# Position of the large-overflow expert fallback within the pipelined expert-pair loop, relative to staging of the next pair's activations

A Trainium2 kernel in Tile, reviewed for correctness before it was run.

## The reference

~~~python
import math
import jax, jax.numpy as jnp
from jax import lax
import numpy as np
D_MODEL = 1024
BATCH = 1
SEQ = 512
DEPTH = 1
D_MIX = D_MODEL
HEAD_DIM = 64
SB_HEADS = 8
SB_WIDTH = SB_HEADS * HEAD_DIM
SG_HEADS = 8
SG_WIDTH = SG_HEADS * HEAD_DIM
D_IN = 3 * SB_WIDTH + 2 * SG_WIDTH
CHUNK = 128
Q_BLOCK = 128
N_GROUPS = 4
EXPERTS_PER_GROUP = 8
TOP_K = 2
D_EXPERT = 512
EPS = 1e-6
kernel_name = "hymba_style_stickbreak_sgmlp_hiermoe"
def rmsnorm(x, g):
    xf = x.astype(jnp.float32)
    y = xf * lax.rsqrt(jnp.mean(xf * xf, axis=-1, keepdims=True) + EPS)
    return (y * g.astype(jnp.float32)).astype(x.dtype)
def stick_breaking_attention(q, k, v):
    B, S, H, Dh = q.shape
    nb = S // Q_BLOCK
    scale = 1.0 / math.sqrt(Dh)
    k = k.transpose(0, 2, 1, 3)
    v = v.transpose(0, 2, 1, 3)
    q_blocks = q.transpose(0, 2, 1, 3).reshape(B, H, nb, Q_BLOCK, Dh).transpose(2, 0, 1, 3, 4)
    key_pos = jnp.arange(S)
    def one_block(args):
        qb, blk = args
        z = jnp.einsum('bhqd,bhkd->bhqk', qb, k).astype(jnp.float32) * scale
        q_pos = blk * Q_BLOCK + jnp.arange(Q_BLOCK)
        mask = key_pos[None, :] < q_pos[:, None]
        log_beta = jax.nn.log_sigmoid(z)
        log_1m_beta = jnp.where(mask, jax.nn.log_sigmoid(-z), 0.0)
        after = lax.cumsum(log_1m_beta, axis=log_1m_beta.ndim - 1, reverse=True) - log_1m_beta
        a = jnp.where(mask, jnp.exp(log_beta + after), 0.0)
        return jnp.einsum('bhqk,bhkd->bhqd', a.astype(v.dtype), v)
    out = lax.map(one_block, (q_blocks, jnp.arange(nb)))
    return out.transpose(1, 0, 3, 2, 4).reshape(B, S, H * Dh)
def chunked_spatial_gating(u, vg, sg_norm_g, w_spatial, b_spatial):
    B, S, _ = u.shape
    nc = S // CHUNK
    u = jax.nn.gelu(u)
    vg = rmsnorm(jax.nn.gelu(vg), sg_norm_g)
    vg = vg.reshape(B, nc, CHUNK, SG_HEADS, HEAD_DIM)
    causal = jnp.tril(jnp.ones((CHUNK, CHUNK), dtype=w_spatial.dtype))
    w_masked = w_spatial * causal[None]
    mixed = jnp.einsum('hts,bcshd->bcthd', w_masked, vg) + b_spatial.T[None, None, :, :, None]
    return u * mixed.reshape(B, S, SG_WIDTH)
def hierarchical_moe(x, w_router_group, b_router_group, w_router_expert, b_router_expert,
                     w_gate, w_up, w_down):
    B, S, D = x.shape
    xt = x.reshape(-1, D)
    n = xt.shape[0]
    g_logits = (xt @ w_router_group).astype(jnp.float32) + b_router_group.astype(jnp.float32)
    g_probs = jax.nn.softmax(g_logits, axis=-1)
    g_idx = jnp.argmax(g_logits, axis=-1)
    g_onehot = jax.nn.one_hot(g_idx, N_GROUPS, dtype=jnp.float32)
    g_weight = jnp.sum(g_probs * g_onehot, axis=-1)
    e_logits_all = jnp.einsum('nd,gde->nge', xt, w_router_expert).astype(jnp.float32) \
        + b_router_expert.astype(jnp.float32)[None]
    e_logits = jnp.sum(e_logits_all * g_onehot[:, :, None], axis=1)
    e_probs = jax.nn.softmax(e_logits, axis=-1)
    top_p, top_i = lax.top_k(e_probs, TOP_K)
    top_p = top_p / jnp.sum(top_p, axis=-1, keepdims=True)
    e_w = jnp.sum(jax.nn.one_hot(top_i, EXPERTS_PER_GROUP, dtype=jnp.float32) * top_p[..., None], axis=1)
    combine = (g_onehot[:, :, None] * (g_weight[:, None] * e_w)[:, None, :]).astype(x.dtype)
    out = jnp.zeros((n, D), dtype=x.dtype)
    for g in range(N_GROUPS):
        h = jax.nn.silu(jnp.einsum('nd,edf->nef', xt, w_gate[g])) * jnp.einsum('nd,edf->nef', xt, w_up[g])
        out = out + jnp.einsum('nef,efd->nd', h * combine[:, g, :, None], w_down[g])
    return out.reshape(B, S, D)
def setup_inputs(seed: int = 0) -> dict:
    key = jax.random.key(seed)
    ks = jax.random.split(key, 20)
    f32 = jnp.float32
    nrm = lambda k, shape, s: jax.random.normal(k, shape, f32) * s
    gain = lambda k, shape: 1.0 + 0.02 * jax.random.normal(k, shape, f32)
    L, G, E = DEPTH, N_GROUPS, EXPERTS_PER_GROUP
    return {
        "x": jax.random.normal(ks[0], (BATCH, SEQ, D_MODEL), f32),
        "attn_norm_g": gain(ks[1], (L, D_MODEL)),
        "w_in": nrm(ks[2], (L, D_MODEL, D_IN), D_MODEL ** -0.5),
        "sg_norm_g": gain(ks[3], (L, SG_WIDTH)),
        "w_spatial": nrm(ks[4], (L, SG_HEADS, CHUNK, CHUNK), CHUNK ** -0.5),
        "b_spatial": gain(ks[5], (L, SG_HEADS, CHUNK)),
        "sb_out_norm_g": gain(ks[6], (L, SB_WIDTH)),
        "sg_out_norm_g": gain(ks[7], (L, SG_WIDTH)),
        "w_out": nrm(ks[8], (L, D_MIX, D_MODEL), D_MIX ** -0.5),
        "ffn_norm_g": gain(ks[9], (L, D_MODEL)),
        "w_router_group": nrm(ks[10], (L, D_MODEL, G), D_MODEL ** -0.5),
        "b_router_group": nrm(ks[11], (L, G), 0.01),
        "w_router_expert": nrm(ks[12], (L, G, D_MODEL, E), D_MODEL ** -0.5),
        "b_router_expert": nrm(ks[13], (L, G, E), 0.01),
        "w_gate": nrm(ks[14], (L, G, E, D_MODEL, D_EXPERT), D_MODEL ** -0.5),
        "w_up": nrm(ks[15], (L, G, E, D_MODEL, D_EXPERT), D_MODEL ** -0.5),
        "w_down": nrm(ks[16], (L, G, E, D_EXPERT, D_MODEL), D_EXPERT ** -0.5),
        "final_norm_g": gain(ks[17], (D_MODEL,)),
    }
def reference(x, attn_norm_g, w_in, sg_norm_g, w_spatial, b_spatial, sb_out_norm_g, sg_out_norm_g,
              w_out, ffn_norm_g, w_router_group, b_router_group, w_router_expert, b_router_expert,
              w_gate, w_up, w_down, final_norm_g):
    B, S, _ = x.shape
    h = x
    for layer in range(DEPTH):
        hn = rmsnorm(h, attn_norm_g[layer])
        proj = hn @ w_in[layer]
        q, k, v, u, vg = jnp.split(proj, [SB_WIDTH, 2 * SB_WIDTH, 3 * SB_WIDTH, 3 * SB_WIDTH + SG_WIDTH], axis=-1)
        shp = (B, S, SB_HEADS, HEAD_DIM)
        sb_out = stick_breaking_attention(q.reshape(shp), k.reshape(shp), v.reshape(shp))
        sg_out = chunked_spatial_gating(u, vg, sg_norm_g[layer], w_spatial[layer], b_spatial[layer])
        mixed = jnp.concatenate([rmsnorm(sb_out, sb_out_norm_g[layer]),
                                 rmsnorm(sg_out, sg_out_norm_g[layer])], axis=-1)
        h = h + mixed @ w_out[layer]
        hn = rmsnorm(h, ffn_norm_g[layer])
        h = h + hierarchical_moe(hn, w_router_group[layer], b_router_group[layer],
                                 w_router_expert[layer], b_router_expert[layer],
                                 w_gate[layer], w_up[layer], w_down[layer])
    return rmsnorm(h, final_norm_g)
_drawn_inputs = setup_inputs
def setup_inputs(seed=0):
    import zlib
    import numpy as np
    out = dict(_drawn_inputs(seed))
    spreads = {}
    factors = {'sg_norm_g': 5.018,
     'b_spatial': 3.899,
     'sb_out_norm_g': 3.166,
     'sg_out_norm_g': 4.167,
     'ffn_norm_g': 3.012,
     'b_router_group': 4.4,
     'b_router_expert': 4.963,
     'final_norm_g': 2.876}
    for name, (base, spread) in spreads.items():
        noise = np.random.default_rng([zlib.crc32(name.encode()), seed]).standard_normal(out[name].shape)
        drawn = base * np.exp(spread * noise) if base else spread * noise
        out[name] = __import__('jax').numpy.asarray(drawn.astype(out[name].dtype))
    for name, factor in factors.items():
        out[name] = (out[name] * factor).astype(out[name].dtype)
    return out
~~~

## The kernel before

This version deadlocked:

~~~text
DeadlockException: Deadlock detected!
Tile w20_0_0_0_2738 (needed by I-2673, BassTileConditionalBlock from kernel.py::1016) is waiting for a slot of tag 'xs' of pool 'mo' (bufs=2); only 1 of that tag's slots is held (by xs2_2643), but this control-flow block can't start until as many are free as its body uses.
If the tiles on a line above must be live at the same time, raise bufs= for their tag or give some of them another tag.
  line 1153, in kernel: with tile.TileContext(nc) as tc:
~~~

Parts that the change does not touch are left out, as marked.

~~~python
from contextlib import ExitStack
import concourse.bass as bass
import concourse.tile as tile
from concourse import mybir
from concourse.masks import make_identity
from concourse._compat import with_exitstack
F32 = mybir.dt.float32
F32R = mybir.dt.float32r
BF = mybir.dt.bfloat16
I32 = mybir.dt.int32
AF = mybir.ActivationFunctionType
OP = mybir.AluOpType
AX = mybir.AxisListType
ET = mybir.EngineType
PS = bass.MemoryType.PSUM
DR = bass.MemoryType.DRAM
P = 128
T = 512
NCH = 4
D = 1024
KD = 8
NH = 8
E = 32
F = 512
EPS = 1e-6
BIG = 1.0e30
SLOTS = 64
PAD = 4096.0
BUSY = (4, 2, 2, 4, 4)
WARM = 10
LAG = 0
LEAD = 4
LEADT = 9
RPOOL = (1, 3)
PROG = (
# ... lines 36 to 62 left out
NSB = 8
SPL = (0, 0, 1, 1, 2, 3, 4, 5, 5)
@with_exitstack
def layer_kernel(ctx, tc, xr, xT, gT, w_inT, w_inR, sgg, wsT, bsp, sbg, sog, w_out, ffp, ffg, wr, br,
# ... lines 67 to 71 left out
    per = ctx.enter_context(tc.tile_pool(name="per", bufs=1))
    split = ctx.enter_context(tc.tile_pool(name="split", bufs=NSB))
    splits = [split] * NSB
    ringa = ctx.enter_context(tc.tile_pool(name="ringa", bufs=4))
    dram = ctx.enter_context(tc.tile_pool(name="dram", bufs=1, space=DR))
    h = per.tile([P, NCH, D], F32, name="h")
    xn_d = dram.tile([T, D], F32, name="xn_d")
    def raw_half(name, pool=None):
        return (pool or ringa).tile([P, 2048], F32, tag="b", name=name)
# ... lines 81 to 83 left out
    def more_splits(n, name, at):
        pool = ctx.enter_context(tc.tile_pool(name=name, bufs=n, side="right"))
        splits[at:at] = [pool] * n
        return pool
    def split_piece(src, name, pool=False):
        hi, lo = (next_split().tile(list(src.shape), F32R, tag="hi", name=f"{i}_{name}") for i in ("hi", "lo"))
# ... lines 90 to 98 left out
    pair = [ctx.enter_context(tc.tile_pool(name=f"half{i}", bufs=1)) for i in range(2)]
    fea = fea_s.enter_context(tc.tile_pool(name="fea", bufs=1))
    feb = feb_s.enter_context(tc.tile_pool(name="feb", bufs=1))
    xt = xtp.enter_context(tc.tile_pool(name="xtp", bufs=1, side="right")).tile([P, KD, T], F32, name="xt")
    gTs = per.tile([P, KD], F32, name="gTs")
# ... lines 104 to 129 left out
    identf = per.tile([P, P], F32, name="identf")
    make_identity(nc, identf)
    jp = feb.tile([P, P], I32, name="jp")
    nc.gpsimd.iota(jp, pattern=[[1, P]], base=0, channel_multiplier=-1)
    mhalf = per.tile([P, NCH], F32, name="mhalf")
    nc.gpsimd.memset(mhalf, -0.5)
    slotf = per.tile([P, P], F32, name="slotf")
    nc.gpsimd.iota(slotf, pattern=[[1, P]], base=0, channel_multiplier=0, allow_small_or_imprecise_dtypes=True)
    tlocf = per.tile([P, 1], F32, name="tlocf")
    nc.gpsimd.iota(tlocf, pattern=[[0, 1]], base=0, channel_multiplier=1, allow_small_or_imprecise_dtypes=True)
    tokc = per.tile([P, NCH], F32, name="tokc")
    nc.gpsimd.iota(tokc, pattern=[[P, NCH]], base=-int(PAD), channel_multiplier=1, allow_small_or_imprecise_dtypes=True)
    desc = per.tile([P, 32], F32, name="desc")
# ... lines 143 to 147 left out
    mp = attp.enter_context(tc.tile_pool(name="mp", bufs=2, space=PS))
    zp = zps.enter_context(tc.tile_pool(name="zp", bufs=2, space=PS))
    def busy(pool, tag, n):
        ps = pool.tile([P, 512], F32, tag=tag, name="idle")
        for _ in range(n):
            nc.tensor.matmul(ps[:, :P], identf, identf, start=True, stop=True)
    xhi = fea.tile([P, KD, T], F32R, tag="m", name="xhi")
    xlo = [t_[:, k] for t_ in [pair[i].tile([P, 4, T], F32R, tag="b", name=f"xlo{i}") for i in range(2)]
# ... lines 156 to 158 left out
    def split_pairs(i):
        hi, lo = (next_split().tile([P, KD, P], F32R, tag="hi", name=f"{n}_w0_{i}") for n in ("hi", "lo"))
# ... lines 161 to 167 left out
    zq = zp.tile([P, 3, T], F32, tag="z", name="zq")
# ... lines 169 to 180 left out
    identb = feb.tile([P, P], BF, name="identb")
    nc.vector.tensor_copy(identb, identf)
    ucum = feb.tile([P, P], F32R, name="ucum")
    nc.vector.tensor_scalar(ucum, jp, 0.0, -1.0, op0=OP.is_le, op1=OP.mult)
    mones = feb.tile([P, P], F32R, name="mones")
    nc.vector.tensor_scalar(mones, jp, 0.0, -1.0, op0=OP.mult, op1=OP.add)
    cmask = feb.tile([P, P], BF, name="cmask")
    nc.vector.tensor_scalar(cmask, jp, 0.0, -BIG, op0=OP.is_le, op1=OP.mult)
    sggs = per.tile([P, NCH], F32, name="sggs")
    sbgs = per.tile([P, NCH], F32, name="sbgs")
    sogs = per.tile([P, NCH], F32, name="sogs")
    for t_, s_ in ((sggs, sgg), (sbgs, sbg), (sogs, sog)):
        dma(t_, s_)
    ms1 = per.tile([P, NCH], F32, name="ms1")
    rs1 = per.tile([P, NCH], F32, name="rs1")
    vgn = feb.tile([P, NCH, 512], F32, name="vgn")
    uT = feb.tile([P, NCH, T], F32, name="uT")
    M = {0: [feb.tile([P, NCH, T], F32R, name=n_) for n_ in ("m0h", "m0l")]}
    rsB = feb.tile([P, T], F32, name="rsB")
    xtp.close()
    att = ExitStack()
    ap_ = att.enter_context(tc.tile_pool(name="ap", bufs=1, side="right"))
    vr = ap_.tile([P, NCH, 512], F32, name="vr")
    steps, needs, at_step = [], [], [0]
    def add_T(t_, i, evac, lead, pool=False):
        cell, base = {}, len(steps)
        needs.append((base - lead, lambda: cell.update(w=split_T(t_, i, pool))))
        def step(k):
            if k == 0:
                cell["ps"] = mp.tile([P, T], F32, tag="mm", name=f"pT{t_}_{i}")
# ... lines 211 to 215 left out
    def add_R(i, evac, order, lead, pool):
# ... lines 217 to 219 left out
        def step(c, k):
            if k == 0:
                cell["ps", c] = mp.tile([P, 512], F32, tag="mm", name=f"pR{i}_{c}")
# ... lines 223 to 242 left out
    OFF = {0: 0, 1: 512, 3: 896, 2: 1024}
    ZW = 1280
    st, QK = {}, {}
    def evac_qk(hp, nm, ps, scale):
        t = ap_.tile([P, T], F32, tag="qk", bufs=2, name=f"{nm}{hp}")
        nc.vector.scalar_tensor_tensor(t, ps, scale, rsB, op0=OP.mult, op1=OP.mult)
        evacs.append((hp, lambda: parts_qk(hp, nm, t)))
    def parts_qk(hp, nm, t):
        st_ = ap_.tile([P, 2, T], F32R, tag=nm + "s", name=f"{nm}s{hp}")
        lo = ap_.tile([P, T], F32R, tag=nm + "l", name=f"{nm}l{hp}") if nm == "q" else None
# ... lines 253 to 278 left out
    def att_qk(hd):
        hp, r0 = hd // 2, (hd % 2) * 64
        z = zp.tile([P, 1536], F32, tag="z", name=f"z{hd}")
# ... lines 282 to 294 left out
        st[hd] = {"z": z, "t": ap_.tile([P, ZW], F32, tag="t", bufs=2, name=f"t{hd}")}
# ... lines 296 to 303 left out
    def att_hi(hd, nm, copy):
        src = st[hd]["t"][:, 0 if nm == "s" else 512:]
        hi = st[hd][nm + "h"] = ap_.tile(list(src.shape), F32R, tag=nm + "h", name=f"{nm}h{hd}")
        copy(hi, src)
    def att_lo(hd, nm):
        src, hi = st[hd]["t"][:, 0 if nm == "s" else 512:], st[hd][nm + "h"]
        lo = st[hd][nm + "l"] = ap_.tile(list(src.shape), F32R, tag=nm + "l", name=f"{nm}l{hd}")
# ... lines 311 to 321 left out
    WITHIN = [(0, 0, 512), (512, 512, 512), (1024, 1024, 256)]
    LATER = [(OFF[c] + P, OFF[c + 1] - 512, T - (c + 1) * P) for c in range(NCH - 1)]
    def att_exp(hd):
        nc.scalar.activation(st[hd]["t"], st[hd]["z"][:, :ZW], AF.Exp)
    def att_av(hp):
# ... lines 327 to 332 left out
        sb = feb.tile([P, T], F32, tag="sb", name=f"sb{hp}")
# ... lines 334 to 337 left out
    def branch_sq(b, src, hp, pool):
        if hp == 0:
            sqs[b] = pool.tile([P, T], F32, name=f"sq{b}")
            nc.scalar.activation(sqs[b], src, AF.Square)
        else:
            t = feb.tile([P, T], F32, tag="sqt", bufs=2, name=f"sqt{b}_{hp}")
# ... lines 344 to 350 left out
    def branch_scale(b):
        pm = mp.tile([P, T], F32, tag="mm", name=f"pm{b}")
# ... lines 353 to 355 left out
        msb = per.tile([P, NCH], F32, name=f"msb{b}")
        nc.vector.tensor_copy(msb, pm[:, :NCH])
        rsb[b] = per.tile([P, NCH], F32, name=f"rb{b}")
        rsqrt(rsb[b], msb, NCH)
    meanc = feb.tile([P, 1], F32, name="meanc")
    nc.vector.memset(meanc, 1.0 / 512.0)
    msv = feb.tile([P, NCH], F32, name="msv")
    rsv = feb.tile([P, NCH], F32, name="rsv")
# ... lines 364 to 369 left out
    def gelu_vg(c, ps):
        nc.scalar.activation(vgn[:, c], ps, AF.Gelu_apprx_tanh, scale=rs1[:, c:c + 1])
        sq_ = feb.tile([P, T], F32, tag="sqt", bufs=2, name=f"sqv{c}")
# ... lines 373 to 457 left out
    ringb = ctx.enter_context(tc.tile_pool(name="ringb", bufs=2, side="right"))
    split2 = more_splits(4, "split2", len(splits))
    keep = ctx.enter_context(tc.tile_pool(name="keep", bufs=1, side="right"))
    split_mixed()
    fem = feb_s.enter_context(tc.tile_pool(name="fem", bufs=1, side="right"))
    wst = fem.tile([P, NH, P], F32, name="wst")
    bB = fem.tile([P, NCH, P], F32, name="bB")
    tril = fem.tile([P, P], F32, name="tril")
# ... lines 466 to 471 left out
    W = {}
# ... lines 473 to 483 left out
    def quarter_slot(pool):
        return lambda name: [pool.tile([P, 1024], F32, tag="hi", name=f"{name}_{m}") for m in range(2)]
# ... lines 486 to 505 left out
    m1_ = fea.tile([P, 2, NCH, T], F32R, tag="m", name="m1")
# ... lines 507 to 512 left out
    op_ = wp.enter_context(tc.tile_pool(name="op", bufs=3, space=PS))
    tp = wp.enter_context(tc.tile_pool(name="tp", bufs=1, space=PS))
    rp = wp.enter_context(tc.tile_pool(name="rp", bufs=1, space=PS))
# ... lines 516 to 523 left out
    def mix(hp):
        mx = mp.tile([P, T], F32, tag="mm", name=f"mx{hp}")
# ... lines 526 to 530 left out
        tmp = feb.tile([P, T], F32, tag="sqt", bufs=2, name=f"tm{hp}")
# ... lines 532 to 542 left out
    def u_first(x, u):
        n, c = divmod(u, 4)
        if x == "o":
            bank0.append(op_.tile([P, 512], F32, tag="o", name=f"o0_{n}_{c}"))
# ... lines 547 to 567 left out
    ringc = ctx.enter_context(tc.tile_pool(name="ringc", bufs=3, side="right"))
    early = ctx.enter_context(tc.tile_pool(name="early", bufs=1, side="right"))
    xg = [early.tile([P, D], F32, name=f"xg{i}") for i in range(2)]
# ... lines 571 to 573 left out
    rw = rws.enter_context(tc.tile_pool(name="rw", bufs=1, side="right"))
    wrs = rw.tile([P, KD, 36], F32, name="wrs")
    dma(wrs, wr)
    ffgs = rw.tile([P, KD], F32, name="ffgs")
    dma(ffgs, ffg)
    brB = rw.tile([P, 36], F32, name="brB")
    dma(brB, bcast(br, 36))
    ffB = rw.tile([P, KD, P], F32, name="ffB")
# ... lines 582 to 585 left out
    trib = keep.tile([P, P], BF, name="trib")
    nc.gpsimd.tensor_scalar(trib, slotf, tlocf, None, op0=OP.is_gt)
    onesb = keep.tile([P, P], BF, name="onesb")
    nc.gpsimd.memset(onesb, 1.0)
    lg = rp.tile([P, NCH, 36], F32, name="lg")
    pos_ps = rp.tile([P, 160], F32, name="pos_ps")
    sps = mp.tile([P, 2, 16], F32, tag="mm", name="sps")
    sqj = mp.tile([P, 512], F32, tag="mm", name="sqj")
    msh = rw.tile([P, 2, NCH], F32, name="msh")
    rs2 = per.tile([P, NCH], F32, name="rs2")
    L = rw.tile([P, NCH, 36], F32, name="L")
    G4 = L[:, :, :4]
    gm = rw.tile([P, NCH], F32, name="gm")
    m1 = rw.tile([P, NCH], F32, name="m1")
    m2 = rw.tile([P, NCH], F32, name="m2")
    oab = keep.tile([P, 2, NCH, 32], BF, name="oab")
    code = rw.tile([P, 2, NCH, 2, 32], BF, name="code")
    soh = rw.tile([P, 2, NCH, SLOTS], BF, name="soh")
    pos = keep.tile([P, 2, NCH], F32, name="pos")
    hT, xn = {}, {}
    def rt(name, *shape, dt=F32):
        return rw.tile([P, *shape], dt, name=name)
# ... lines 608 to 616 left out
    def with_gain(c, n, eng):
        if n == 0:
            xn[c] = rw.tile([P, KD, P], F32, tag="xn", bufs=2, name=f"xn{c}")
# ... lines 620 to 625 left out
    def turn(c, n):
        pt = tp.tile([P, 512], F32, tag="pt", name=f"pt{c}_{n}")
# ... lines 628 to 630 left out
        hT[c, n] = rw.tile([P, 4, P], F32, tag="hT", name=f"hT{c}_{n}")
# ... lines 632 to 636 left out
    def first_max(name, val, mx, n):
        sc = rw.tile([P, n], F32, tag=f"sc{n}", name=name + "_s")
        m = rw.tile([P, 1], F32, tag="fm", bufs=4, name=name + "_m")
# ... lines 640 to 644 left out
    def route(c):
# ... lines 646 to 651 left out
        pen = rw.tile([P, 4], F32, tag="pen", name=f"pen{c}")
        nc.vector.tensor_scalar(pen, sc, m, -BIG, op0=OP.not_equal, op1=OP.mult)
        yield
        em = rw.tile([P, 32], F32, tag="em", name=f"em{c}")
# ... lines 656 to 683 left out
    def positions(c):
        for w in range(2):
            jk = rw.tile([P, 32], F32, tag="jk", name=f"jk{c}_{w}")
# ... lines 687 to 693 left out
    def shifted(base, pool, name):
        sh = pool.tile([P, 2, NCH], F32, tag="ssh", bufs=1, name=f"ssh{name}")
# ... lines 696 to 704 left out
    def rows(ps):
        tl = rw.tile([P, 16], F32, name="stl")
        nc.vector.tensor_scalar(tl, ps[:, 0], PAD, None, op0=OP.add)
        gi = keep.tile([P, 16], I32, name="gi")
        nc.vector.scalar_tensor_tensor(gi, ps[:, 1], 128.0, tl, op0=OP.mult, op1=OP.add)
        return gi
    R = [route(c) for c in range(NCH)]
    def u_step(x, u):
        c, n = divmod(u, 2)
        pc, pn = divmod(u - 1, 2)
        if x == "o" and u < 8:
            bank1.append(op_.tile([P, 512], F32, tag="o", name=f"o1_{n}_{c}"))
# ... lines 717 to 755 left out
    ge = keep.tile([P, NCH, 4], F32, name="ge")
# ... lines 757 to 759 left out
    rr = keep.tile([P, NCH], F32, name="rr")
# ... lines 761 to 772 left out
    GI = rows(sps)
# ... lines 774 to 781 left out
    cnt = keep.tile([P, 66], I32, name="cnt")
    cov = rt("cov", 32)
    tot = keep.tile([P, 1], F32, name="tot")
    okt = keep.tile([P, 1], F32, name="okt")
# ... lines 786 to 794 left out
    mo = ctx.enter_context(tc.tile_pool(name="mo", bufs=1))
    psg = ctx.enter_context(tc.tile_pool(name="psg", bufs=2, space=PS))
    psy = ctx.enter_context(tc.tile_pool(name="psy", bufs=1, space=PS))
    psm = ctx.enter_context(tc.tile_pool(name="psm", bufs=5, space=PS))
    NP = E // 2
    XS, GU, GO, SG, HT, HO, YS, OHT = {}, {}, {}, {}, {}, {}, {}, {}
    def bank(name, *shape):
        return psm.tile([P, *shape], F32, tag="m", name=name)
# ... lines 803 to 809 left out
    def prep_pair(p):
        XS[p] = mo.tile([P, KD, P], F32, tag="xs", bufs=2, name=f"xs{p}")
# ... lines 812 to 815 left out
    zero = mo.tile([P, P], F32, name="zero")
    nc.gpsimd.memset(zero, 0.0)
    tokf = mo.tile([P, T], F32, name="tokf")
# ... lines 819 to 824 left out
    def gu(e):
        GU[e] = psg.tile([P, F], F32, tag="gu", name=f"gu{e}")
        gate_up(e, GU[e], XS[e // 2][:, :, halves[e % 2][1]])
    def evac(e, ps, name, scale=1.0):
        s = mo.tile([P, 4, P], F32, tag="s" + name, bufs=2, name=f"s{name}{e}")
# ... lines 830 to 834 left out
    def gated(e, ft, name):
        g = mo.tile([P, 4, SLOTS], F32, tag="g" + name, name=f"g{name}{e}")
        nc.scalar.activation(g, ft[:, :, :SLOTS], AF.Silu)
        ht = mo.tile([P, 4, SLOTS], F32, tag="h" + name, bufs=4 if name == "g" else 2, name=f"h{name}{e}")
# ... lines 839 to 851 left out
                                     start=j == 0, stop=j == 3, skip_group_check=True)
    def results(p):
        yh, yl = (mo.tile([P, D], F32R, tag=t_, name=f"{t_}{p}") for t_ in ("yh", "yl"))
        for n in range(2):
            cs = slice(n * 512, (n + 1) * 512)
            nc.scalar.activation(yh[:, cs], YS[p][n], AF.Copy, scale=tab[:, 1, p:p + 1])
            nc.vector.scalar_tensor_tensor(yl[:, cs], YS[p][n], tab[:, 1, p:p + 1], yh[:, cs].bitcast(F32),
                                           op0=OP.mult, op1=OP.subtract)
        YS[p] = (yh, yl)
        OHT[p] = mo.tile([P, T], F32R, tag="oh", name=f"oh{p}")
        nc.vector.tensor_scalar(OHT[p], tokf, tab[:, 0, p:p + 1], None, op0=OP.is_equal)
    def add_rows(ps, p, u, first, last):
        c, n = divmod(u, 2)
        for i, y in enumerate(YS[p]):
            nc.tensor.matmul(ps, OHT[p][:, c * P:(c + 1) * P], y[:, n * 512:(n + 1) * 512], start=first and i == 0,
                             stop=last and i == 1, skip_group_check=True)
    def into_h(ps, u):
        c, n = divmod(u, 2)
        cs = slice(n * 512, (n + 1) * 512)
        nc.vector.tensor_tensor(h[:, c, cs], ps, h[:, c, cs], op=OP.add)
    def combine(p, *units):
        for u in units:
            ps = bank(f"cb{p}_{u}", 512)
            add_rows(ps, p, u, True, True)
            into_h(ps, u)
    tab = keep.tile([P, 2, NP], F32, name="tab")
    def weights(name):
        gs, den = (mo.tile([P, NCH], F32, tag=t_, name=t_ + name) for t_ in ("gs", "den"))
        cw = mo.tile([P, 2, NCH], F32, tag="cw", name="cw" + name)
        cf = mo.tile([P, 8, 2, 32], F32, tag="cf", name="cf" + name)
        tred(gs, ge, OP.add)
        nc.vector.scalar_tensor_tensor(den, rr, 1.0, gs, op0=OP.add, op1=OP.mult)
        nc.vector.reciprocal(cw[:, 0], den)
        nc.vector.tensor_tensor(cw[:, 1], cw[:, 0], rr, op=OP.mult)
        for w in range(2):
            for i, v in enumerate((tokc, cw[:, w])):
                nc.gpsimd.tensor_tensor(cf[:, w * NCH:(w + 1) * NCH, i], oab[:, w],
                                        v[:, :, None].to_broadcast([P, NCH, 32]), op=OP.mult)
        return cf, cw
    tabo = keep.tile([P, 34], F32, name="tabo")
    cell = {}
    def tables():
        cf, cw = weights("t")
        ohf = mo.tile([P, 8, SLOTS], F32, tag="yh", name="ohf")
        onehot(ohf, slotf, pos, SLOTS)
        fl = mo.tile([P, 2, NCH], BF, name="fl")
        nc.vector.tensor_scalar(fl, pos, float(SLOTS), okt, op0=OP.is_ge, op1=OP.mult)
        cell.update(cf=cf, cw=cw, ohf=ohf, fl=fl)
        ovr = mo.tile([P, 2, NCH, 34], F32, tag="yl", name="ovr")
        for w in range(2):
            nc.gpsimd.tensor_copy(ovr[:, w, :, 2:], oab[:, w])
            nc.gpsimd.tensor_copy(ovr[:, w, :, 0], tokc)
            nc.gpsimd.tensor_copy(ovr[:, w, :, 1], cw[:, w])
        cell.update(ovr=ovr)
    def tables_2():
        cf, ohf, fl = cell["cf"], cell["ohf"], cell["fl"].rearrange("p w c -> p (w c)")
        ps = bank("pst", 2, NP)
        for i in range(8):
            for r, rs_ in halves:
                nc.tensor.matmul(ps[rs_], ohf[:, i], cf[:, i, :, r::2], start=i == 0, stop=i == 7,
                                 skip_group_check=True)
        nc.vector.tensor_copy(tab[:, 1], ps[:, 1])
        nc.vector.tensor_scalar(tab[:, 0], ps[:, 0], PAD, None, op0=OP.add)
        pr = bank("pr", 8)
        nc.tensor.matmul(pr, trib, fl, start=True, stop=False, skip_group_check=True)
        for j in range(1, 8):
            nc.tensor.matmul(pr[:, j:], onesb, fl[:, :8 - j], start=False, stop=j == 7, skip_group_check=True)
        rk = mo.tile([P, 2, NCH], F32, name="rk")
        nc.vector.scalar_tensor_tensor(rk.rearrange("p w c -> p (w c)"), pr, 1.0, fl, op0=OP.add, op1=OP.mult)
        ohv = mo.tile([P, 8, P], F32, tag="yh", name="ohv")
        for r, rs_ in halves:
            onehot(ohv[:, :, rs_], lab1, rk, SLOTS)
        cell.update(ohv=ohv)
    def tables_3():
        ps = bank("pso", 34)
        ovr = cell["ovr"].rearrange("p w c x -> p (w c) x")
        for i in range(8):
            nc.tensor.matmul(ps, cell["ohv"][:, i], ovr[:, i], start=i == 0, stop=i == 7)
        nc.vector.tensor_copy(tabo, ps)
        nc.vector.tensor_scalar(tabo[:, :1], tabo[:, :1], PAD, None, op0=OP.add)
        gio = mo.tile([P, 1], I32, name="gio")
        nc.vector.tensor_copy(gio, tabo[:, :1])
        xgo = mo.tile([P, D], F32, tag="yl", name="xgo")
        nc.gpsimd.memset(xgo, 0.0)
        gather(xgo[:SLOTS], gio[:SLOTS])
        cell.update(xgo=xgo)
    lab1 = mo.tile([P, SLOTS], F32, name="lab1")
    nc.gpsimd.iota(lab1, pattern=[[1, SLOTS]], base=1, channel_multiplier=0, allow_small_or_imprecise_dtypes=True)
    xso = mo.tile([P, KD, SLOTS], F32, name="xso")
    yo = psy.tile([P, 512], F32, tag="yo", name="yo")
    over = {}
    def has_over(e):
        if e not in over:
            over[e] = nc.values_load(cnt[:1, 34 + e:35 + e], engines=[ET.PE], min_val=0, max_val=T)
        return tc.If(over[e] > 0)
    def gu_over(e):
        GO[e] = psg.tile([P, F], F32, tag="gu", name=f"go{e}")
        with has_over(e):
            gate_up(e, GO[e], xso)
        SG["o", e] = evac(e, GO[e], "o", tabo[:, 2 + e:3 + e])
    def act_over(e):
        ft = bank(f"fo{e}", 4, P)
        with has_over(e):
            turned(ft, SG["o", e])
        HO[e] = gated(e, ft, "o")
    def down_over(e):
        with has_over(e):
            for j in range(4):
                for n, rs_ in halves:
                    nc.tensor.matmul(yo[rs_], HO[e][:, j], W[e, 2, j][:, n * 512:(n + 1) * 512], start=False,
                                     stop=False, skip_group_check=True)
    EN = [ET.PE, ET.Activation, ET.DVE, ET.Pool, ET.SP]
    def big(e, nm, gi, tf, a, b):
        def tl(t_, *shape):
            n = shape[0] * (P if len(shape) > 1 else 1)
            return t_[:, :n].rearrange("p (a b) -> p a b", b=P) if len(shape) > 1 else t_[:, :n]
        def weights_of(i):
            for j in range(4):
                w = mo.tile([P, 1024], F32, tag="xs", bufs=2, name=f"w2{nm}_{i}_{j}")
                dma(w, (w_gate, w_up, w_down)[i][e][:, j * 1024:(j + 1) * 1024])
                yield j, w
        xg2 = tl(a, D)
        nc.gpsimd.memset(xg2, 0.0)
        gather(xg2, gi[:, e:e + 1])
        x2 = tl(b, KD, P)
        for n in range(2):
            px = bank(f"p2{nm}_{n}", 4, P)
            for k in range(4):
                kk = 4 * n + k
                nc.tensor.transpose(px[:, k], xg2[:, kk * P:(kk + 1) * P], identf)
            nc.vector.tensor_copy(x2[:, 4 * n:4 * n + 4], px)
        pg = []
        for i in range(2):
            ps = bank(f"g2{nm}_{i}", F)
            for j, w in weights_of(i):
                for k in range(2):
                    nc.tensor.matmul(ps, x2[:, 2 * j + k], w[:, k * 512:(k + 1) * 512], start=j == 0 and k == 0,
                                     stop=j == 3 and k == 1)
            pg.append(ps)
        g2 = tl(a, 4, P)
        nc.scalar.activation(g2, pg[0].rearrange("s (p j) -> s j p", j=4), AF.Silu)
        nc.vector.tensor_tensor(g2, pg[1].rearrange("s (p j) -> s j p", j=4), g2, op=OP.mult)
        ft = bank(f"f2{nm}", 4, P)
        for j in range(4):
            nc.tensor.transpose(ft[:, j], g2[:, j], identf)
        h2 = tl(b, 4, P)
        nc.vector.tensor_copy(h2, ft)
        y2 = tl(a, D)
        py = [bank(f"yy{nm}_{n}", 512) for n in range(2)]
        for j, w in weights_of(2):
            for n in range(2):
                nc.tensor.matmul(py[n], h2[:, j], w[:, n * 512:(n + 1) * 512], start=j == 0, stop=j == 3)
        for n in range(2):
            nc.scalar.activation(y2[:, n * 512:(n + 1) * 512], py[n], AF.Copy, scale=tf[:, 1, e:e + 1])
        oh = tl(b, T)
        nc.vector.tensor_scalar(oh, tokf, tf[:, 0, e:e + 1], None, op0=OP.is_equal)
        for c in range(NCH):
            for n in range(2):
                cs = slice(n * 512, (n + 1) * 512)
                ps = bank(f"c2{nm}_{c}_{n}", 512)
                nc.tensor.matmul(ps, oh[:, c * P:(c + 1) * P], y2[:, cs], start=True, stop=True)
                nc.vector.tensor_tensor(h[:, c, cs], ps, h[:, c, cs], op=OP.add)
    def beyond():
        n_over = nc.values_load(cnt[:1, 32:33], engines=EN, min_val=0, max_val=2 * T)
        with tc.If(n_over > SLOTS):
            cf, _ = weights("b")
            for j in range(4):
                oh2 = mo.tile([P, 8, P], F32, tag="yh", name=f"oh2{j}")
                onehot(oh2, slotf, shifted(SLOTS + P * j, mo, f"x{j}"), P)
                ps = bank(f"pt2{j}", 2, 32)
                for i in range(8):
                    nc.tensor.matmul(ps.rearrange("p a e -> p (a e)"), oh2[:, i],
                                     cf[:, i].rearrange("p a e -> p (a e)"), start=i == 0, stop=i == 7)
                tf = mo.tile([P, 2, 32], F32, tag="tf", name=f"tf{j}")
                gi = mo.tile([P, 32], I32, tag="gi2", name=f"gi2{j}")
                nc.vector.tensor_copy(tf, ps)
                nc.vector.tensor_scalar(tf[:, 0], tf[:, 0], PAD, None, op0=OP.add)
                nc.vector.tensor_copy(gi, tf[:, 0])
                for e in range(E):
                    n_e = nc.values_load(cnt[:1, e:e + 1], engines=EN, min_val=0, max_val=T)
                    with tc.If(n_e > SLOTS + j * P):
                        a, b = (mo.tile([P, D], F32, tag=t_, name=f"{t_}x{e}_{j}") for t_ in ("yh", "yl"))
                        big(e, f"{e}_{j}", gi, tf, a, b)
    gu(0)
    tables()
    SG[0] = evac(0, GU[0], "g")
    load_next(4)
    tables_2()
    gu(1)
    load_next(4)
    SG[1] = evac(1, GU[1], "g")
    tables_3()
    nc.tensor.matmul(yo, zero, tokf, start=True, stop=False, skip_group_check=True)
    act(0)
    prep_pair(1)
    act(1)
    prep(xso, cell["xgo"], "o")
    gu_over(0)
    gu_over(1)
    for p in range(1, NP):
        a, b = 2 * p, 2 * p + 1
        if p == 2:
            beyond()
        gu(a)
        SG[a] = evac(a, GU[a], "g")
        load_next(4)
        act_over(a - 2)
        act_over(b - 2)
        down(p - 1)
        down_over(a - 2)
        down_over(b - 2)
        load_next(4)
        results(p - 1)
        gu(b)
        SG[b] = evac(b, GU[b], "g")
        load_next(4)
        gu_over(a)
        act(a)
        combine(p - 1, 0, 1, 2, 3)
        act(b)
        combine(p - 1, 4, 5, 6, 7)
        gu_over(b)
        if p + 1 < NP:
            prep_pair(p + 1)
    finB = mo.tile([P, D], F32, tag="xs", bufs=2, name="finB")
    dma(finB, bcast(fing, D))
    p = NP - 1
    act_over(2 * p)
    act_over(2 * p + 1)
    down_over(2 * p)
    down_over(2 * p + 1)
    nc.tensor.matmul(yo, zero, tokf, start=False, stop=True, skip_group_check=True)
    yoh, yol = (mo.tile([P, 512], F32R, tag="sg", bufs=2, name=t_) for t_ in ("yoh", "yol"))
    oho = mo.tile([P, T], F32R, tag="cf", name="oho")
    nc.scalar.activation(yoh, yo, AF.Copy, scale=tabo[:, 1:2])
    nc.vector.scalar_tensor_tensor(yol, yo, tabo[:, 1:2], yoh.bitcast(F32), op0=OP.mult, op1=OP.subtract)
    nc.vector.tensor_scalar(oho, tokf, tabo[:, :1], None, op0=OP.is_equal)
    down(p)
    results(p)
    ms3 = mo.tile([P, NCH, 2], F32, name="ms3")
    rs3 = mo.tile([P, NCH], F32, name="rs3")
    sq3 = mo.tile([P, 512], F32, tag="so", bufs=2, name="sq3")
    for u in range(8):
        c, n = divmod(u, 2)
        rs_, cs = halves[n][1], slice(n * 512, (n + 1) * 512)
        ps = bank(f"cl{u}", 512)
        for i, y in enumerate((yoh, yol)):
            nc.tensor.matmul(ps, oho[rs_, c * P:(c + 1) * P], y[rs_], start=i == 0, stop=False, skip_group_check=True)
        add_rows(ps, p, u, False, True)
        into_h(ps, u)
        nc.scalar.activation(sq3, h[:, c, cs], AF.Square, scale=1.0 / 32.0, accum_out=ms3[:, c, n:n + 1])
        if n == 1:
            nc.vector.tensor_scalar(ms3[:, c, :1], ms3[:, c, :1], ms3[:, c, 1:], EPS, op0=OP.add, op1=OP.add)
            nc.gpsimd.tensor_tensor(rs3[:, c:c + 1], ms3[:, c, :1], mhalf[:, :1], op=OP.pow)
            for m in range(2):
                cs = slice(m * 512, (m + 1) * 512)
                nc.vector.scalar_tensor_tensor(h[:, c, cs], h[:, c, cs], rs3[:, c:c + 1], finB[:, cs], op0=OP.mult,
                                               op1=OP.mult)
                dma(out[c * P:(c + 1) * P, cs], h[:, c, cs])
    begin.close()
def lay_out(x, attn_norm_g, w_in, sg_norm_g, w_spatial, b_spatial, sb_out_norm_g, sg_out_norm_g, w_out,
            ffn_norm_g, w_router_group, b_router_group, w_router_expert, b_router_expert,
            w_gate, w_up, w_down, final_norm_g):
    import numpy as np
    c = np.ascontiguousarray
    def cols(v, n):
        return c(v.reshape(n, P).T)
    xs = x.reshape(T, D)
    wr = np.concatenate([w_router_group[0]] + [w_router_expert[0, g] for g in range(4)], axis=1)
    br = np.concatenate([b_router_group[0], b_router_expert[0].reshape(-1)])
    return {
        "xr": c(xs),
        "xT": c(xs.T.reshape(KD, P, T).transpose(1, 0, 2)),
        "gT": cols(attn_norm_g[0], KD),
        "w_inT": c(w_in[0].reshape(KD, P, 20, P).transpose(1, 2, 0, 3)[:, [0, 4, 1, 5, 2, 6, 3, 7, 12, 13, 14, 15]]),
        "w_inR": c(w_in[0].reshape(KD, P, 5, 512).transpose(1, 2, 0, 3)[:, [2, 4]]),
        "sgg": cols(sg_norm_g[0], NCH),
        "wsT": c(w_spatial[0].transpose(2, 0, 1)),
        "bsp": c(b_spatial[0]),
        "sbg": cols(sb_out_norm_g[0], NCH),
        "sog": cols(sg_out_norm_g[0], NCH),
        "w_out": c(w_out[0].reshape(2, NCH, P, D).transpose(0, 2, 1, 3)),
        "ffp": c(ffn_norm_g[0].reshape(P, KD).T.reshape(1, D)),
        "ffg": cols(ffn_norm_g[0], KD),
        "wr": c(wr.reshape(KD, P, 36).transpose(1, 0, 2)),
        "br": c(br.reshape(1, 36)),
        "w_gate": c(w_gate.reshape(E, P, KD * F)),
        "w_up": c(w_up.reshape(E, P, KD * F)),
        "w_down": c(w_down.reshape(E, P, 4 * D)),
        "fing": c(final_norm_g.reshape(1, D)),
    }
_OUT = (1, 512, 1024)
def kernel(**inputs):
    import numpy as np
    import concourse.bacc as bacc
    from concourse.bass_utils import run_bass_kernel_spmd
    nc = bacc.Bacc("TRN2", target_bir_lowering=False, num_devices=1)
    arrays = lay_out(**{k: np.asarray(v) for k, v in inputs.items()})
    aps = {k: nc.dram_tensor(k, a.shape, mybir.dt.from_np(a.dtype), kind="ExternalInput").ap()
           for k, a in arrays.items()}
    res = nc.dram_tensor("res", (T, D), F32, kind="ExternalOutput").ap()
    with tile.TileContext(nc) as tc:
        layer_kernel(tc, **aps, out=res)
    r = run_bass_kernel_spmd(nc, [arrays], core_ids=[0])
    return r.results[0]["res"].reshape(_OUT)
~~~

## The change

The MoE loop runs expert pairs in a software pipeline and calls `beyond()` once. That fallback processes assignments past slot 64 when their total exceeds the 64-row overflow tile. Its weight pieces share tag `xs` with the transposed activations of each pair. The call moves to the end of the first trip, before `prep_pair(2)`, so that both `xs` slots are free when the conditional block starts.

~~~diff
--- before.py
+++ after.py
@@ -1049,10 +1049,8 @@
     gu_over(0)
     gu_over(1)
     for p in range(1, NP):
         a, b = 2 * p, 2 * p + 1
-        if p == 2:
-            beyond()
         gu(a)
         SG[a] = evac(a, GU[a], "g")
         load_next(4)
         act_over(a - 2)
@@ -1070,8 +1068,10 @@
         combine(p - 1, 0, 1, 2, 3)
         act(b)
         combine(p - 1, 4, 5, 6, 7)
         gu_over(b)
+        if p == 1:
+            beyond()
         if p + 1 < NP:
             prep_pair(p + 1)
     finB = mo.tile([P, D], F32, tag="xs", bufs=2, name="finB")
     dma(finB, bcast(fing, D))
~~~

## The check

The check is the build for the chip, then a run in the instruction-level simulator with its race detector on. The run must end, and the outputs must be finite and agree with the reference within bounds. The ways it can end:

A. it passes
B. a data race: two accesses to the same memory (SBUF, PSUM or DRAM) that nothing orders, a PSUM bank conflict among them
C. a semaphore race: a wait that different increments can meet, or an increment or clear that is not ordered with a wait and can change what the wait sees
D. deadlock or hang: instructions wait on each other for ever, whether the build finds the cycle, the simulator stops, or the run times out
E. NaN or inf turns up in an output or on the way
F. wrong values: finite, but they differ from the reference by more than the check allows
G. a read of memory that was never written or still holds another tile's data, or an access out of bounds
H. the build refuses the kernel: no space, an operand or instruction that the hardware rules do not allow, or a check of the builder such as low-precision accumulation
I. the chip stops the program with an error

## The review, before the run

**Slots of `xs` (bufs=2).** This is the reported fault, so it comes first.
- The body of `beyond()` uses both slots through `w = mo.tile([P, 1024], F32, tag="xs", bufs=2, ...)`.
- Before the change, `prep_pair(2)` ran at the end of trip p=1 and `beyond()` at the head of p=2. `xs2` could be released only by `gu(4)` and `gu(5)`, which follow the block. One slot held and two needed gives the deadlock.
- After the change, `xs0` was last read by `gu(0)` and `gu(1)`, before the loop. `xs1` was last read by `gu(2)` and `gu(3)` in p=1, above the call.
- `xs2` is first written after the block. First writes of one tag follow code order, so it cannot take a slot early. Held count at the block: 0 of 2.
- All users are 4 KiB per partition (`[P, KD, P]`, `[P, 1024]`, `finB`), so the slot size is unchanged.

**Other tags that the block needs.** Only `prep_pair(2)` changes sides, so the old state carries over.
- `yh`/`yl` (one slot each): `results(0)` fills them, and their last reads are in `combine(0, 4, 5, 6, 7)`, just above. Inside the block, `oh2{j}` is finished before the nested blocks take `a, b`.
- `gs`, `den`, `cw`, `cf`: the `"t"` set is last read in `tables` and `tables_2`.
- PSUM tag `m` (5 banks): `YS[0]` is drained by `results(0)`, the `act` banks by `gated`, and the `combine` banks by `into_h`. All five can be free. `prep_pair(2)` now takes its banks afterwards.
- `tf`, `gi2`, `ssh`: reused over four `j` trips, each done before the next.
- The old message names only `xs`, and `xs` is the last new tag that the body reaches. This supports the other tags being satisfied.

**Tiles live across the block.** `SG["o", 2]`, `SG["o", 3]` (tag `so`), `HT[2]`, `HT[3]` (tag `hg`) and the weight ring use tags the body never touches. `yo` is open for accumulation in its own bank in `psy`. The Trainium skill's PSUM page says a starting matmul clears written-bits only in its own bank and quadrants, so starts in `psm` leave `yo` alone. `over[2]` and `over[3]` stay live in PE registers, as at the old position.

**Data order.** The block reads `cnt`, `oab`, `pos`, `ge`, `rr`, `tokc` and `tokf`, and gathers normalised rows. All are ready before the loop. It adds into `h` through `nc.vector.tensor_tensor(h[:, c, cs], ps, ...)`. Addition order against `combine` matters only at fp32 rounding. The final norm reads `h` much later.

**Body of `big`.**
- `w_gate` rows are d = 8p+k and `w_down` rows are f = 4p+j. The `"s (p j) -> s j p"` view matches the latter.
- Reuse of `a` (`xg2`, `g2`, `y2`) and `b` (`x2`, `h2`, `oh`) is sequential and tracked per tile.
- `fl` is multiplied by `okt`, which appears to keep the small overflow path and this one exclusive. The lines that compute `okt` are left out.

**Control flow.** `EN` lists all five engines, so every engine that issues work or DMA in the body evaluates the branch. There are 4 × 32 = 128 nested conditionals, each with a short-lived register per engine. No semaphore is written by hand. The call runs once, at p=1 of trips 1 to 15.

**Unwritten reads.** `gu_over` and `act_over` evacuate `GO[e]` and `fo{e}` even when their conditional matmuls are skipped. Those reads then see stale PSUM. The tables or a later conditional discard the values. The change does not alter this, but nothing shown proves that the simulator accepts it.

**Least trust.** The build stages after scheduling, for the large nested conditional, and the stale reads above. The deadlock stopped the shown version before either was exercised. The slot arithmetic itself closes.

Chances: A 68%, B 4%, C 3%, D 8%, E 2%, F 4%, G 5%, H 5%, I 1%.

Forecast: A.

## The result

The version read memory that it had not written, or went out of bounds.

~~~text
RuntimeError: Attempt to read data for psum tensor go0_2339 (id: 80) accessed memory that's potentially conflicting with
  - gu0_2164 (line 826, id: 69)
~~~

## The repair

A later version passed the same check. Against the failing version:

~~~diff
--- before.py
+++ after.py
@@ -819,22 +819,21 @@
     nc.gpsimd.iota(tokf, pattern=[[1, T]], base=0, channel_multiplier=0, allow_small_or_imprecise_dtypes=True)
     def gate_up(e, ps, xs):
         for k in range(KD):
             for i, rs_ in halves:
                 w = W[e, i, k // 2][:, k % 2 * 512:(k % 2 + 1) * 512]
                 nc.tensor.matmul(ps[rs_], xs[:, k], w, start=k == 0, stop=k == KD - 1, skip_group_check=True)
     def gu(e):
         GU[e] = psg.tile([P, F], F32, tag="gu", name=f"gu{e}")
         gate_up(e, GU[e], XS[e // 2][:, :, halves[e % 2][1]])
-    def evac(e, ps, name, scale=1.0):
-        s = mo.tile([P, 4, P], F32, tag="s" + name, bufs=2, name=f"s{name}{e}")
-        nc.scalar.activation(s, ps.rearrange("s (p j) -> s j p", j=4), AF.Copy, scale=scale)
-        return s
+    def evac(e):
+        SG[e] = mo.tile([P, 4, P], F32, tag="sg", bufs=2, name=f"sg{e}")
+        nc.scalar.copy(SG[e], GU[e].rearrange("s (p j) -> s j p", j=4))
     def turned(ft, s):
         for j in range(4):
             nc.tensor.transpose(ft[:, j], s[:, j], identf)
     def gated(e, ft, name):
         g = mo.tile([P, 4, SLOTS], F32, tag="g" + name, name=f"g{name}{e}")
         nc.scalar.activation(g, ft[:, :, :SLOTS], AF.Silu)
         ht = mo.tile([P, 4, SLOTS], F32, tag="h" + name, bufs=4 if name == "g" else 2, name=f"h{name}{e}")
         nc.vector.tensor_tensor(ht, ft[:, :, SLOTS:], g, op=OP.mult)
         return ht
@@ -936,35 +935,34 @@
         gather(xgo[:SLOTS], gio[:SLOTS])
         cell.update(xgo=xgo)
     lab1 = mo.tile([P, SLOTS], F32, name="lab1")
     nc.gpsimd.iota(lab1, pattern=[[1, SLOTS]], base=1, channel_multiplier=0, allow_small_or_imprecise_dtypes=True)
     xso = mo.tile([P, KD, SLOTS], F32, name="xso")
     yo = psy.tile([P, 512], F32, tag="yo", name="yo")
     over = {}
     def has_over(e):
         if e not in over:
-            over[e] = nc.values_load(cnt[:1, 34 + e:35 + e], engines=[ET.PE], min_val=0, max_val=T)
+            over[e] = nc.values_load(cnt[:1, 34 + e:35 + e], engines=[ET.PE, ET.Activation, ET.DVE], min_val=0, max_val=T)
         return tc.If(over[e] > 0)
     def gu_over(e):
-        GO[e] = psg.tile([P, F], F32, tag="gu", name=f"go{e}")
+        s = SG["o", e] = mo.tile([P, 4, P], F32, tag="so", bufs=2, name=f"so{e}")
         with has_over(e):
-            gate_up(e, GO[e], xso)
-        SG["o", e] = evac(e, GO[e], "o", tabo[:, 2 + e:3 + e])
-    def act_over(e):
-        ft = bank(f"fo{e}", 4, P)
-        with has_over(e):
-            turned(ft, SG["o", e])
-        HO[e] = gated(e, ft, "o")
+            ps = psg.tile([P, F], F32, tag="gu", name=f"go{e}")
+            gate_up(e, ps, xso)
+            nc.scalar.activation(s, ps.rearrange("s (p j) -> s j p", j=4), AF.Copy, scale=tabo[:, 2 + e:3 + e])
     def down_over(e):
         with has_over(e):
+            ft = bank(f"fo{e}", 4, P)
+            turned(ft, SG["o", e])
+            ht = gated(e, ft, "o")
             for j in range(4):
                 for n, rs_ in halves:
-                    nc.tensor.matmul(yo[rs_], HO[e][:, j], W[e, 2, j][:, n * 512:(n + 1) * 512], start=False,
+                    nc.tensor.matmul(yo[rs_], ht[:, j], W[e, 2, j][:, n * 512:(n + 1) * 512], start=False,
                                      stop=False, skip_group_check=True)
     EN = [ET.PE, ET.Activation, ET.DVE, ET.Pool, ET.SP]
     def big(e, nm, gi, tf, a, b):
         def tl(t_, *shape):
             n = shape[0] * (P if len(shape) > 1 else 1)
             return t_[:, :n].rearrange("p (a b) -> p a b", b=P) if len(shape) > 1 else t_[:, :n]
         def weights_of(i):
             for j in range(4):
                 w = mo.tile([P, 1024], F32, tag="xs", bufs=2, name=f"w2{nm}_{i}_{j}")
@@ -1028,62 +1026,58 @@
                 nc.vector.tensor_scalar(tf[:, 0], tf[:, 0], PAD, None, op0=OP.add)
                 nc.vector.tensor_copy(gi, tf[:, 0])
                 for e in range(E):
                     n_e = nc.values_load(cnt[:1, e:e + 1], engines=EN, min_val=0, max_val=T)
                     with tc.If(n_e > SLOTS + j * P):
                         a, b = (mo.tile([P, D], F32, tag=t_, name=f"{t_}x{e}_{j}") for t_ in ("yh", "yl"))
                         big(e, f"{e}_{j}", gi, tf, a, b)
     gu(0)
     tables()
-    SG[0] = evac(0, GU[0], "g")
+    evac(0)
     load_next(4)
     tables_2()
     gu(1)
     load_next(4)
-    SG[1] = evac(1, GU[1], "g")
+    evac(1)
     tables_3()
     nc.tensor.matmul(yo, zero, tokf, start=True, stop=False, skip_group_check=True)
     act(0)
     prep_pair(1)
     act(1)
     prep(xso, cell["xgo"], "o")
     gu_over(0)
     gu_over(1)
     for p in range(1, NP):
         a, b = 2 * p, 2 * p + 1
         gu(a)
-        SG[a] = evac(a, GU[a], "g")
+        evac(a)
         load_next(4)
-        act_over(a - 2)
-        act_over(b - 2)
         down(p - 1)
         down_over(a - 2)
         down_over(b - 2)
         load_next(4)
         results(p - 1)
         gu(b)
-        SG[b] = evac(b, GU[b], "g")
+        evac(b)
         load_next(4)
         gu_over(a)
         act(a)
         combine(p - 1, 0, 1, 2, 3)
         act(b)
         combine(p - 1, 4, 5, 6, 7)
         gu_over(b)
         if p == 1:
             beyond()
         if p + 1 < NP:
             prep_pair(p + 1)
     finB = mo.tile([P, D], F32, tag="xs", bufs=2, name="finB")
     dma(finB, bcast(fing, D))
     p = NP - 1
-    act_over(2 * p)
-    act_over(2 * p + 1)
     down_over(2 * p)
     down_over(2 * p + 1)
     nc.tensor.matmul(yo, zero, tokf, start=False, stop=True, skip_group_check=True)
     yoh, yol = (mo.tile([P, 512], F32R, tag="sg", bufs=2, name=t_) for t_ in ("yoh", "yol"))
     oho = mo.tile([P, T], F32R, tag="cf", name="oho")
     nc.scalar.activation(yoh, yo, AF.Copy, scale=tabo[:, 1:2])
     nc.vector.scalar_tensor_tensor(yol, yo, tabo[:, 1:2], yoh.bitcast(F32), op0=OP.mult, op1=OP.subtract)
     nc.vector.tensor_scalar(oho, tokf, tabo[:, :1], None, op0=OP.is_equal)
     down(p)
~~~

## Why

**The fault.** `gu_over` writes its PSUM tile under a condition and reads it without one:

`GO[e] = psg.tile([P, F], F32, tag="gu", name=f"go{e}")`
`with has_over(e):`
`    gate_up(e, GO[e], xso)`
`SG["o", e] = evac(e, GO[e], "o", tabo[:, 2 + e:3 + e])`

`evac` issues `nc.scalar.activation(s, ps.rearrange(...), AF.Copy, scale=scale)` outside the `If`. When the count for expert `e` is not above zero, the matmuls are skipped and ScalarE reads a tile that nothing wrote.

**How the message arises.** Pool `psg` has `bufs=2`, and all its tiles use tag `gu`.
- Before the loop the tiles are first written in the order `gu(0)`, `gu(1)`, `gu_over(0)`.
- `gu0` and `gu1` take the two slots. `go0` takes the slot of `gu0`, which is free once `SG[0] = evac(0, GU[0], "g")` has read it.
- For the build, the conditional block is the first write of `go0`, so the slot is handed over.
- At run time the block was evidently skipped. Had it run, `gate_up` would have written both halves of `go0` with `start=k == 0`.
- The bytes therefore still belonged to `gu0`, and the read of `go0` named `gu0_2164 (line 826, id: 69)`. Line 826 is the `psg.tile` call in `gu`.

`act_over` has the same shape: `turned(ft, SG["o", e])` is conditional, while `HO[e] = gated(e, ft, "o")` reads `ft` always. It would probably have been refused too (not run).

**Relation to the change.** `gu_over(0)` stands before the `for p` loop, so moving `beyond()` neither made nor touched this fault. The earlier version carried the same lines, but its deadlock was found while building and no instruction was simulated. The new run got past the build, so the move did cure the `xs` deadlock. The repair leaves `beyond()` in its new place.

**What the repair does.** Three groups of lines cure the fault.
- `gu_over` now allocates `go{e}`, fills it and reads it inside one `with has_over(e):`.
- `act_over` is removed. `down_over` now holds the `fo{e}` bank, `turned`, `gated` and the down matmuls under the same condition. `SG["o", e]` is allocated outside, but it is written and read only when that condition holds.
- `has_over` loads the count on `[ET.PE, ET.Activation, ET.DVE]`. The blocks used to hold only PE instructions. They now hold ScalarE and VectorE ones, so those engines must take the branch too.

This is a cure: on the skipped path no instruction reads the unwritten tiles. The new `evac(e)` signature and `nc.scalar.copy` are tidying that follows from `gu_over` no longer calling it. Dropping the `act_over` calls from the loop and tail follows from the merge.

**Not settled.** The value of `cnt[:1, 34:35]` is not printed, so the skipped branch is inferred from the message and from `gate_up`. The lines that fill `cnt` and `halves` are left out. How far `beyond()` ran in the failing version is not shown.

## On a chip

Probably only the checker objects. On a chip `evac` and `gated` would read old PSUM data, but `turned` and the matmuls of `down_over` that would use the results sit under the same `over[e] > 0`, so the values are dropped and the loss is time, on ScalarE and VectorE at least. This rests on the code, and on the PSUM page of the Trainium skill, which says that PSUM data persist until overwritten; no chip run is shown.

## The review in hindsight

The review found the exact place and then let it go. Under "Unwritten reads" it wrote that `gu_over` and `act_over` "evacuate `GO[e]` and `fo{e}` even when their conditional matmuls are skipped", and that those reads "see stale PSUM". That is the fault, yet G received 5%.

The wrong step was to rest on the next sentence: "The tables or a later conditional discard the values." It is right about the values, but it answers whether the result is right, not whether the read is allowed. The review then said that "nothing shown proves that the simulator accepts it" and still forecast a pass, so an open suspicion was given too little weight.

Two counts from printed code would have closed it the other way. `psg` has `bufs=2` and one tag, so the third tile, `go0`, must reuse the bytes of `gu0` or `gu1` (by the message, of `gu0`). The branch exists to be skipped when an expert has no overflow, so one such expert among 32 is enough to expose the read.

"The change does not alter this" was true but gave no comfort, because the deadlocked version had never run those lines. The review noticed that as well, under "Least trust".

The `xs` arithmetic was right: the build went through, and the passing version keeps `beyond()` where the change put it.

## What to carry to other kernels

For every tile whose first write is inside a conditional block, find its readers and ask what they see when the block is skipped. A conditional write is enough for the build to give the tile its slot, but on the skipped path the bytes of a reused slot still belong to the slot's previous tile, and the simulator can refuse the read even if the value is later discarded. Where nothing writes such a tile on the skipped path, put the write and all its reads under the same condition, and load the condition on every engine that then works inside. When a change removes a build failure, review the whole kernel, because none of its instructions has been run in that form.
